# A change to a kernel

A Trainium2 kernel in Tile. Each change is traced through the code before it is run; then its result is given, and at the end why.

## The inputs

From the reference program:

~~~python
D_MODEL = 1024
BATCH = 1
SEQ = 1024
DEPTH = 1
D_CONV = D_MODEL
CONV_A_WIDTH = 3
GDN_HEADS = D_MODEL // 128
HEAD_K = 128
HEAD_V = 128
KEY_DIM = GDN_HEADS * HEAD_K
VAL_DIM = GDN_HEADS * HEAD_V
CONV_QKV_WIDTH = 5
N_DIR = 2
CHUNK = 64
NORM_EPS = 1e-6
L2_EPS = 1e-6
SPLITS = (D_CONV, D_CONV, D_CONV, D_CONV,
          KEY_DIM, KEY_DIM, VAL_DIM, VAL_DIM,
          N_DIR * GDN_HEADS, N_DIR * GDN_HEADS,
          D_MODEL, D_MODEL)
N_IN = sum(SPLITS)
kernel_name = "hybrid_conv_gdn_bidir_adaln"
_drawn_inputs = setup_inputs
def setup_inputs(seed: int = 0) -> dict:
    key = jax.random.key(seed)
    ks = jax.random.split(key, 16)
    f32 = jnp.float32
    x = jax.random.normal(ks[0], (BATCH, SEQ, D_MODEL), f32)
    c = jax.random.normal(ks[1], (BATCH, D_MODEL), f32)
    w_ada = jax.random.normal(ks[2], (DEPTH, D_MODEL, 3 * D_MODEL), f32) * D_MODEL ** -0.5
    b_ada = jax.random.normal(ks[3], (DEPTH, 3 * D_MODEL), f32) * 0.02
    norm_w = 1.0 + 0.01 * jax.random.normal(ks[4], (DEPTH, D_MODEL), f32)
    w_in = jax.random.normal(ks[5], (DEPTH, D_MODEL, N_IN), f32) * D_MODEL ** -0.5
    conv_a_w = jax.random.normal(ks[6], (DEPTH, CONV_A_WIDTH, D_CONV), f32) * CONV_A_WIDTH ** -0.5
    conv_qkv_w = jax.random.normal(ks[7], (DEPTH, CONV_QKV_WIDTH, 2 * KEY_DIM + VAL_DIM), f32) * CONV_QKV_WIDTH ** -0.5
    a_log = jnp.log(jax.random.uniform(ks[8], (DEPTH, N_DIR, GDN_HEADS), f32, 1.0, 16.0))
    dt = jnp.exp(jax.random.uniform(ks[9], (DEPTH, N_DIR, GDN_HEADS), f32,
                                    float(np.log(1e-3)), float(np.log(1e-1))))
    dt_bias = dt + jnp.log(-jnp.expm1(-dt))
    gdn_norm_w = 1.0 + 0.01 * jax.random.normal(ks[10], (DEPTH, HEAD_V), f32)
    w_pa = jax.random.normal(ks[11], (DEPTH, D_CONV, D_MODEL), f32) * D_CONV ** -0.5
    w_pb = jax.random.normal(ks[12], (DEPTH, VAL_DIM, D_MODEL), f32) * VAL_DIM ** -0.5
    w_o = jax.random.normal(ks[13], (DEPTH, D_MODEL, D_MODEL), f32) * D_MODEL ** -0.5
    final_norm_w = 1.0 + 0.01 * jax.random.normal(ks[14], (D_MODEL,), f32)
    return {"x": x, "c": c, "w_ada": w_ada, "b_ada": b_ada, "norm_w": norm_w, "w_in": w_in,
            "conv_a_w": conv_a_w, "conv_qkv_w": conv_qkv_w, "a_log": a_log, "dt_bias": dt_bias,
            "gdn_norm_w": gdn_norm_w, "w_pa": w_pa, "w_pb": w_pb, "w_o": w_o,
            "final_norm_w": final_norm_w}
def setup_inputs(seed=0):
    import zlib
    import numpy as np
    out = dict(_drawn_inputs(seed))
    spreads = {}
    factors = {'norm_w': 5.217, 'gdn_norm_w': 64.0, 'final_norm_w': 33.173, 'a_log': 8.0, 'dt_bias': 8.0}
    for name, (base, spread) in spreads.items():
        noise = np.random.default_rng([zlib.crc32(name.encode()), seed]).standard_normal(out[name].shape)
        drawn = base * np.exp(spread * noise) if base else spread * noise
        out[name] = __import__('jax').numpy.asarray(drawn.astype(out[name].dtype))
    for name, factor in factors.items():
        out[name] = (out[name] * factor).astype(out[name].dtype)
    return out
~~~

## The kernel

This version passes the check below. Parts that the changes do not touch are left out, as marked.

~~~python
from contextlib import ExitStack, contextmanager
import concourse.bass as bass
import concourse.tile as tile
from concourse import mybir
from concourse._compat import with_exitstack
from concourse.masks import make_identity
F32 = mybir.dt.float32
F32R = mybir.dt.float32r
AF = mybir.ActivationFunctionType
ALU = mybir.AluOpType
PSUM = bass.MemoryType.PSUM
DRAM = bass.MemoryType.DRAM
P = 128
T = 1024
KT = 8
H = 8
NC = 8
EPS = 1e-6
NEG = -1.0e30
A_BG, A_CG, A_X, A_Z, Q0, K0, V0, Z0, G_A, G_B = (8 * i for i in range(10))
START = 6
RESERVE = 3
PLAIN = (2, 6)
AHEAD = 5
HOPS = {'same': 0.15, 'other': 0.2, 'from pe': 0.4, 'to pe': 0.35}
ORDER = "x0 b x1 x2 x3 k0 a0 x4 x5 x6 x7 q0 a1 v0 a2 a3 a4 a5 a6 a7".split()
SPLIT = 2
XS = 'apvapvav'
EV = 'vvva'
LW = "gg"
ADA = (0, 1)
LO_POOL = (2, 5)
KORDER = (0, 2, 4, 6, 1, 3, 5, 7)
class Op:
    def __init__(self, engine, issue, cost, extra, table, prio, seq):
        self.engine, self.issue, self.cost, self.extra, self.table = engine, issue, cost, extra, table
        self.key, self.ready, self.left, self.after = (prio, seq), 0.0, 0, []
class Slot:
    def __init__(self):
        self.read, self.write, self.fill = {}, {}, {}
        self.reads, self.writes, self.fills = [], [], []
class Scheduler:
    WINDOW = 3.413
    def __init__(self, pe):
        self.pe, self.t, self.prio, self.seq = pe, 0.0, 2, 0
        self.where, self.count, self.slots = {}, {}, {}
        self.free, self.queue, self.table, self.waiting = {}, {}, None, 0
        self.done, self.held, self.busy = set(), set(), {}
    @contextmanager
    def priority(self, n):
        before, self.prio = self.prio, n
        yield
        self.prio = before
    def hop(self, a, b):
        return HOPS["same" if a == b else "from pe" if a == "pe" else "to pe" if b == "pe" else "other"]
    def after(self, engine, *ends):
        return max((t + self.hop(e, engine) for d in ends for e, t in d.items()), default=0.0)
    def clock(self, columns):
        tick = int(self.t / self.WINDOW)
        self.busy[tick] = self.busy.get(tick, 0) + columns
        return 2265.0 if self.busy.get(tick - 1, 0) > 3060 else 1132.0
    def next_slot(self, pool, tag, bufs):
        return id(pool), tag, self.count.get((id(pool), tag), 0) % bufs
    def place(self, ap, pool, tag, bufs):
        self.where[ap.tensor.name] = self.next_slot(pool, tag, bufs)
        self.count[id(pool), tag] = self.count.get((id(pool), tag), 0) + 1
        return ap
    def parts(self, ap):
        name = ap.tensor.name
        slot = self.where.get(name, name)
        if ap.space == DRAM:
            return [self.slots.setdefault((slot, 0), Slot())]
        p = ap.start_partition() // 32
        return [self.slots.setdefault((slot, i), Slot()) for i in range(p, p + (ap.shape[0] + 31) // 32)]
    def clear(self, slot):
        parts = [self.slots[slot, i] for i in range(4) if (slot, i) in self.slots]
        return not any(s.reads or s.writes or s.fills for s in parts)
# ... lines 78 to 107 left out
        self.free[op.engine] = at + op.cost + load
# ... lines 109 to 152 left out
    def step(self, stream):
        what, a, back = stream[1][0], stream[1][1:], None
        if what == "bank":
            slot = self.next_slot(a[0], "b", 2)
            self.held.add(slot)
            back = self.place(a[0].tile([P, 512], F32, tag="b", name=a[1]), a[0], "b", 2)
        elif what == "tile":
            pool, shape, tag, name, bufs, dtype = a
            back = self.place(pool.tile(shape, dtype, tag=tag, name=name, bufs=bufs), pool, tag, bufs)
# ... lines 162 to 183 left out
    def run(self, streams):
        live = []
        for g in streams:
            g, self.prio = g if isinstance(g, tuple) else (g, 2)
            live.append([g, next(g), self.prio])
        while live or self.waiting:
            again = True
            while again:
                again = False
                for s in list(live):
                    while s[1][0] in ("need", "tile", "free", "mark") and self.ready(*s[1]) is not None:
# ... lines 195 to 215 left out
            else:
                assert engine is not None, "streams wait for each other"
                op = min((op for op in self.queue[engine] if op.ready <= best), key=lambda op: op.key)
                self.queue[engine].remove(op)
                self.issue(op, best)
class Engine:
    def __init__(self, sched, name, engine):
        self._sched, self._name, self._engine = sched, name, engine
# ... lines 224 to 240 left out
    def __getattr__(self, op):
        real = getattr(self._engine, op)
        def call(*args, **kw):
            aps = [x for x in args if isinstance(x, bass.AP)]
            outs = aps[:1] + [kw[k] for k in ("out", "accum_out") if k in kw]
            ins = aps[1:] + [v for k, v in kw.items() if k not in ("out", "accum_out") and isinstance(v, bass.AP)]
            outs = [o for o in outs if o is not None]
            table = next((x for x in args if x in (AF.Silu, AF.Exp, AF.Sigmoid)), None) if self._name == "act" else None
            cost, extra = self.cost(op, outs, ins, dict(enumerate(args), **kw))
            self._sched.record(self._name, lambda: real(*args, **kw), outs, ins, cost, extra, table, op == "memset")
        return call
@with_exitstack
def block(ctx: ExitStack, tc: tile.TileContext, x, cT, wada, wadag, badaT, nwT, win, wab, cva, cvq,
# ... lines 254 to 256 left out
    V, S, G, Q = (Engine(sched, n, e) for n, e in (("dve", nc.vector), ("act", nc.scalar), ("pool", nc.gpsimd),
                                                   ("dma", nc.sync)))
    def pool(name, bufs, **kw):
        return ctx.enter_context(tc.tile_pool(name=name, bufs=bufs, **kw))
# ... lines 261 to 263 left out
    pg = pool("pg", 2, space=PSUM)
    pc = pool("pc", 2, space=PSUM)
    po = pool("po", 2, space=PSUM)
    ident = cp.tile([P, P], F32, name="ident")
    make_identity(nc, ident)
    neg_half = cp.tile([P, 16], F32, name="neg_half")
    G.memset(neg_half, -0.5)
    pos_half = cp.tile([P, 16], F32, name="pos_half")
    G.memset(pos_half, 0.5)
    cvq_t = cp.tile([P, 24, 5], F32, name="cvq_t")
    cva_t = cp.tile([P, 8, 3], F32, name="cva_t")
    gnw_t = cp.tile([P, 1], F32, name="gnw_t")
    sc_t = cp.tile([P, KT], F32, name="sc_t")
    badaT_t = cp.tile([P, 24], F32, name="badaT_t")
    gcol = cp.tile([P, KT], F32, name="gcol")
    one = cp.tile([P, 1], F32, name="one")
    G.memset(one, 1.0)
    sga_d = dr.tile([8, P, T], F32, name="sga_d")
    y_d = dr.tile([8, P, T], F32, name="y_d")
    sgb_d = dr.tile([8, P, T], F32, name="sgb_d")
    yb_d = dr.tile([8, P, T], F32, name="yb_d")
    gr_d = dr.tile([16, T], F32, name="gr_d")
    er_d = dr.tile([16, T], F32, name="er_d")
    m_d = dr.tile([8, P, T], F32, name="m_d")
    def ch(c, w=P):
        return slice(w * c, w * c + w)
    def mm(out, lhsT, rhs, **kw):
        return "matmul", out, (lhsT, rhs), kw
    def tr(out, in_):
        return "transpose", out, (in_, ident), {}
    def get(pl, name, *deps):
        return "bank", pl, name, deps
    def free(ps):
        return "free", ps
    def tile_of(pl, shape, tag, name, bufs, dtype=F32):
        return "tile", pl, shape, tag, name, bufs, dtype
    def urgent():
        return sched.priority(0)
    def kmul(ps, w, k, half):
        wh, wl = (t[:, ch(KORDER.index(k))] for t in w)
        sl = ch(half, 512)
        yield mm(ps, wh, hhi[k][:, sl], start=k == 0, stop=False)
        yield mm(ps, wh, hlo[k][:, sl], start=False, stop=False)
        yield mm(ps, wl, hhi[k][:, sl], start=False, stop=k == KT - 1)
    weights, wanted, early = {}, [], {}
    def product_of(name, half, pl=pp):
        ps = yield get(pl, f"pp_{name}_{half}", weights[name][0])
        for k in range(KT):
            yield from kmul(ps, weights[name], k, half)
        return ps
    def load_weights(pl, src, name, tag="w", spare=None):
        hi = yield tile_of(pl, [P, KT * P], f"{tag}hi", f"wh_{name}", 2, F32R)
        lo = yield tile_of(pl, [P, KT * P], f"{tag}lo", f"wl_{name}", 2, F32R)
        for q in range(2):
            if spare is None:
                raw = yield tile_of(wp, [P, 512], "wraw", f"wr_{name}_{q}", 2)
            else:
                if q == 0:
                    whole = yield staged(spare, f"wr_{name}")
                raw = whole[:, ch(q, 512)]
            with sched.priority(1):
                Q.dma_start(raw, src[:, ch(q, 512)])
                S.activation(hi[:, ch(q, 512)], raw, AF.Copy)
                (G if LW[q] == "g" else V).tensor_tensor(lo[:, ch(q, 512)], raw, hi[:, ch(q, 512)].bitcast(F32), ALU.subtract)
        weights[name] = hi, lo
        yield "mark", ("w", name)
    def loader(i=0, n=None):
        while n is None or i < n:
            yield "need", ("want", i)
            if wanted[i] is None:
                return
            yield from load_weights(wp, *wanted[i])
            i += 1
    def want(src, name):
        wanted.append(None if src is None else (src, name))
        return "mark", ("want", len(wanted) - 1)
    ctx.enter_context(tc.manual_schedule(engines={nc.tensor.engine}))
    gc_ = ctx.enter_context(tc.tile_pool(name="gc", bufs=1))
    hctx = ctx.enter_context(ExitStack())
    hp = hctx.enter_context(tc.tile_pool(name="hp", bufs=1))
    hhi = [hp.tile([P, T], F32R, name=f"hhi{k}") for k in range(4)]
    hlo = [hp.tile([P, T], F32R, name=f"hlo{k}") for k in range(4)]
    def staged(tag, name, dtype=F32):
        return tile_of(hp, [P, T], tag, name, 1, dtype)
    others = {e.engine for e in (nc.vector, nc.scalar, nc.gpsimd, nc.sync)}
    wp = ctx.enter_context(tc.tile_pool(name="wp", bufs=2, side="right"))
    gctx = ctx.enter_context(ExitStack())
    gctx.enter_context(tc.manual_schedule(engines=others))
    maskF = gc_.tile([P, P], F32, name="maskF")
    maskB = gc_.tile([P, P], F32, name="maskB")
# ... lines 354 to 360 left out
    xpads = [gc_.tile([P, T + 4], F32, name=f"xpad{i}") for i in range(2)]
# ... lines 362 to 364 left out
    gcm = gc_.tile([P, 16, NC], F32, name="gcm")
    beta = gc_.tile([P, 16, NC], F32, name="beta")
    exps = gc_.tile([P, 3, 16, NC], F32, name="exps")
    negeg = gc_.tile([P, 16, NC], F32, name="negeg")
    neggc = gc_.tile([P, 16, NC], F32, name="neggc")
    eg, esuf, gl = exps[:, 0], exps[:, 1], exps[:, 2]
    with tc.tile_pool(name="st", bufs=1) as st:
        cT_t = st.tile([P, KT], F32, name="cT_t")
        nw_t = st.tile([P, KT], F32, name="nw_t")
        alog_t = st.tile([P, 16], F32, name="alog_t")
        dtb_t = st.tile([P, 16], F32, name="dtb_t")
# ... lines 376 to 378 left out
        ones = st.tile([P, P], F32, name="ones")
        G.memset(ones, 1.0)
        triF = st.tile([P, P], F32, name="triF")
        triB = st.tile([P, P], F32, name="triB")
# ... lines 383 to 386 left out
        lowh = st.tile([P, P], F32, name="lowh")
        G.affine_select(out=lowh, in_=ones, pattern=[[0, P]], compare_op=ALU.is_ge, fill=0.0,
                        base=63, channel_multiplier=-1)
        triFc = st.tile([P, P], F32, name="triFc")
        triBc = st.tile([P, P], F32, name="triBc")
        sufF = st.tile([P, P], F32, name="sufF")
        sufB = st.tile([P, P], F32, name="sufB")
# ... lines 394 to 397 left out
        selab = st.tile([64, 32], F32, name="selab")
        V.tensor_tensor(selab, ident[0:64, 0:32], ident[0:64, 32:64], ALU.add)
        ea = st.tile([P, 16], F32, name="ea")
        bp1 = st.tile([P, KT], F32, name="bp1")
        ones_c = ones[:, 0:1]
        xnT = st.tile([P, KT, T], F32, name="xnT")
        mod = st.tile([P, 16], F32, name="mod")
        wabr = st.tile([P, KT, 32], F32, name="wabr")
        Q.dma_start(wabr, wab)
        wab1 = st.tile([P, KT, P], F32R, name="wab1")
        wab2 = st.tile([P, KT, P], F32R, name="wab2")
# ... lines 409 to 530 left out
        def first_weights():
            for n, name, spare in ((K0, "k0", "hlo5"), (Q0, "q0", "hhi4"), (V0, "v0", "hlo4")):
                yield "need", name
                yield from load_weights(wp if n == V0 else st, win[n], name, "w" if n == V0 else "f", spare)
            yield want(win[K0 + 1], "k1")
        def outer(names):
            banks = {}
            for k in range(KT):
                for half in range(2):
                    yield "need", ("h", k, half)
                    for pl, name in names:
                        if (name, half) not in banks:
                            yield "need", ("w", name)
                            banks[name, half] = yield get(pl, f"{name}_{half}")
                        yield from kmul(banks[name, half], weights[name], k, half)
            return banks
        def first_products():
            banks = yield from outer(((po, "k0"), (pp, "q0")))
            for i, name in enumerate(("k0", "q0")):
                for half in range(2):
                    S.activation(xpads[i][:, 2 + 512 * half : 514 + 512 * half], banks[name, half], AF.Copy)
                    yield free(banks[name, half])
# ... lines 553 to 569 left out
        def next_products():
            yield "need", "x"
            banks = yield from outer(((pc, "v0"),))
            early["v0"] = [banks["v0", half] for half in range(2)]
            yield want(win[Q0 + 1], "q1")
            yield "need", ("w", "k1")
            early["k1"] = []
            for half in range(2):
                early["k1"].append((yield from product_of("k1", half, po)))
# ... lines 579 to 625 left out
    gp = gctx.enter_context(tc.tile_pool(name="gp", bufs=1, reuse_waits="tile"))
    junk = gp.tile([P, P], F32, name="sqj")
    et = gp.tile([P, 128], F32, name="et")
    def big(tag, name, bufs=1):
        return tile_of(gp, [P, T], tag, name, bufs)
    def conv5(xp, ct, dst):
        V.tensor_scalar(dst, xp[:, 0:T], cvq_t[:, ct, 0:1], None, ALU.mult)
        for j in range(1, 5):
            V.scalar_tensor_tensor(dst, xp[:, j : j + T], cvq_t[:, ct, j : j + 1], dst, ALU.mult, ALU.add)
        S.activation(dst, dst, AF.Silu)
    npad = [0]
    tiles = {}
    def conv(h, name, ct0, tag, bufs, ready=None):
        xp = xpads[npad[0] % 2]
        npad[0] += 1
        for half in range(2):
# ... lines 642 to 646 left out
        dst = yield big(tag, f"{name}T{h}", bufs)
        conv5(xp, ct0 + h, dst)
        tiles[name, h] = dst
        yield "mark", (name, h)
    def activated(name, j, dst_d, func):
        xp = xpads[npad[0] % 2]
        npad[0] += 1
        for half in range(2):
            ps = yield from product_of(f"{name}{j}", half)
            with urgent():
                S.activation(xp[:, 2 + 512 * half : 514 + 512 * half], ps, func)
            yield free(ps)
        Q.dma_start(dst_d[j], xp[:, 2 : T + 2])
    def silu_z(h):
        sz = yield big("tmp", f"sz{h}", 2)
        for half in range(2):
            ps = yield from product_of(f"z{h}", half)
            with urgent():
                S.activation(sz[:, ch(half, 512)], ps, AF.Silu)
            yield free(ps)
        tiles["z", h] = sz
        yield "mark", ("z", h)
    ghead = {}
    def prep_k(h):
        yield ("need", ("k", h))
        if h >= 3:
            yield ("need", ("chain_e", h - 3))
        kT = tiles["k", h]
        kss = yield tile_of(gp, [P, 5, NC], "kss", f"kss{h}", 3)
        cols = yield tile_of(gp, [P, 3, 2, NC], "cols", f"cols{h}", 3)
        D = []
        for d in range(2):
            D.append((yield big(f"D{d}", f"D{d}_{h}", 3)))
            Q.dma_start(D[d], gr_d[8 * d + h : 8 * d + h + 1, :].to_broadcast([P, T]))
        N = []
        for d in range(2):
            N.append((yield big(f"N{d}", f"N{d}_{h}", 3)))
        N3 = [n.rearrange("p (c i) -> p c i", c=NC) for n in N]
        for half in range(2):
            ps = yield get(pg, f"ktp{h}_{half}", kT)
            for cc in range(4):
                yield tr(ps[:, ch(cc)], kT[:, ch(4 * half + cc)])
            for cc in range(4):
                S.activation(junk, ps[:, ch(cc)], AF.Square, accum_out=kss[:, 0, 4 * half + cc : 4 * half + cc + 1])
            yield free(ps)
        V.tensor_scalar(kss[:, 1], kss[:, 0], EPS, None, ALU.add)
        V.reciprocal(kss[:, 2], kss[:, 1])
        G.tensor_tensor(kss[:, 3], kss[:, 1], pos_half[:, 0:8], ALU.pow)
        bk, nbk, wk = cols[:, 0], cols[:, 1], cols[:, 2]
        for d in range(2):
            V.tensor_tensor(bk[:, d], beta[:, 8 * d + h, :], kss[:, 2], ALU.mult)
# ... lines 698 to 705 left out
        for half in range(2):
# ... lines 707 to 717 left out
        E = yield tile_of(gp, [P, 48, 32], "E", f"E{h}", 1)
# ... lines 719 to 739 left out
        for b in range(4):
            Q.dma_start(N3[0][ch(b, 32), :, ch(b, 32)], s2[0, :, b].rearrange("c r k -> r c k"))
        if h:
            yield ("need", ("vb", h - 1))
        Vb = yield tile_of(gp, [P, NC, 32], "Vb", f"Vb{h}", 1)
        Q.dma_start(Vb, s2[1].rearrange("c b r k -> (b r) c k"))
        ghead[h] = dict(kT=kT, A=D, D=D, N=N, N3=N3, Vb=Vb, bk=bk, wk=wk, sk=kss[:, 3])
        yield ("mark", ("pk", h))
        yield ("mark", ("inv", h))
    def prep_q(h):
        yield ("need", ("pk", h))
        yield ("need", ("q", h))
        if h >= 2:
            yield ("need", ("chain_e", h - 2))
        gh = ghead[h]
        kT, D = gh["kT"], gh["D"]
        qT = tiles["q", h]
        qss = yield tile_of(gp, [P, 3, NC], "qss", f"qss{h}", 2)
        qg = [(yield big("qg0", f"qg0_{h}", 2)), qT]
        er = [qg[0], (yield big("er", f"er{h}", 1))]
        for d in range(2):
            Q.dma_start(er[d], er_d[8 * d + h : 8 * d + h + 1, :].to_broadcast([P, T]))
        for half in range(2):
            ps = yield get(pg, f"qk{h}_{half}", kT, qT)
            for cc in range(4):
                c = 4 * half + cc
                yield mm(ps[:, ch(cc)], kT[:, ch(c)], qT[:, ch(c)])
            for d in range(2):
                V.tensor_tensor(D[d][:, ch(half, 512)], ps, D[d][:, ch(half, 512)], ALU.mult)
            yield free(ps)
        for half in range(2):
            ps = yield get(pg, f"qtp{h}_{half}", qT)
            for cc in range(4):
                yield tr(ps[:, ch(cc)], qT[:, ch(4 * half + cc)])
            for cc in range(4):
                S.activation(junk, ps[:, ch(cc)], AF.Square, accum_out=qss[:, 0, 4 * half + cc : 4 * half + cc + 1])
            yield free(ps)
        V.tensor_scalar(qss[:, 1], qss[:, 0], EPS, 128.0, ALU.add, ALU.mult)
        V.reciprocal(qss[:, 1], qss[:, 1])
        for d in range(2):
            V.tensor_tensor(qg[d], qT, er[d], ALU.mult)
        ktok = yield big("ktok", f"ktok{h}", 2)
        for half in range(2):
            ps = yield get(pg, f"ktk{h}_{half}", kT)
            for cc in range(4):
                yield tr(ps[:, ch(cc)], kT[:, ch(4 * half + cc)])
            S.activation(ktok[:, ch(half, 512)], ps, AF.Copy)
            yield free(ps)
        gh.update(qg=qg, qss=qss, ktok=ktok)
        yield ("need", ("v", h))
        if h >= 2:
            yield ("need", ("out", h - 2))
        vp = gh["vp"] = yield big("vp", f"vp{h}", 2)
        vT, sk = tiles["v", h], gh["sk"]
        for half in range(2):
            ps = yield get(pg, f"vtp{h}_{half}", vT)
            for cc in range(4):
                yield tr(ps[:, ch(cc)], vT[:, ch(4 * half + cc)])
            for cc in range(4):
                c = 4 * half + cc
                S.activation(vp[:, ch(c)], ps[:, ch(cc)], AF.Copy, scale=sk[:, c : c + 1])
            yield free(ps)
        yield ("mark", ("pq", h))
# ... lines 803 to 806 left out
        gh = ghead[h]
        N, N3, Vb = (gh[n] for n in ("N", "N3", "Vb"))
# ... lines 809 to 822 left out
        pairs = ((0, 0, 1), (0, 2, 3), (1, 3, 2), (1, 1, 0))
        def t32(d, b):
            if (d, b) in ((0, 2), (1, 1)):
                return T32[ch(b, 32)]
            return T64[ch(b, 32), :, ch(b % 2, 32)]
# ... lines 828 to 875 left out
    def chain(h):
# ... lines 877 to 880 left out
        gh = ghead[h]
        kT, ktok, A, N, bk, wk = (gh[n] for n in ("kT", "ktok", "A", "N", "bk", "wk"))
        qg, qss, vp = gh["qg"], gh["qss"], gh["vp"]
        U = N
# ... lines 885 to 892 left out
        def omul(c, lt, rt):
            first = sum(seen[4 * (c // 4) : 4 * (c // 4) + 4]) == 0
            seen[c] += 1
            return mm(ob[c // 4][:, ch(c % 4)], lt, rt, start=first,
                      stop=seen[c] == (3 if c in (0, NC - 1) else 4), skip_group_check=True)
# ... lines 898 to 938 left out
        for half in range(2):
# ... lines 940 to 952 left out
    def head_out(h):
        yield ("need", ("chain", h))
        yield ("need", ("z", h))
        sz, os_ = tiles["z", h], ghead[h]["vp"]
        for half in range(2):
            ps = yield get(po, f"otp{h}_{half}", os_)
            for cc in range(4):
                yield tr(ps[:, ch(cc)], os_[:, ch(4 * half + cc)])
            V.scalar_tensor_tensor(sz[:, ch(half, 512)], ps, gnw_t[:, 0:1], sz[:, ch(half, 512)], ALU.mult, ALU.mult)
            yield free(ps)
        Q.dma_start(yb_d[h], sz)
        yield ("mark", ("out", h))
    def fill():
        jobs = []
        for h in range(1, H + 1):
            if h > 1 and h < H:
                jobs.append((Q0 + h, f"q{h}", conv(h, "q", 0, "qT", 2), [("chain_e", h - 2)]))
            if h + 1 < H:
                jobs.append((K0 + h + 1, f"k{h + 1}", conv(h + 1, "k", 8, "kT", 3), [("chain_e", h - 2)] if h > 1 else []))
            if h < H:
                jobs.append((V0 + h, f"v{h}", conv(h, "v", 16, "tmp", 2), [("pq", h - 1)]))
            jobs.append((Z0 + h - 1, f"z{h - 1}", silu_z(h - 1), [("out", h - 2)] if h > 1 else []))
        gates = [(G_A + j, f"ga{j}", activated("ga", j, sga_d, AF.Sigmoid), []) for j in range(8)]
        gates += [(G_B + j, f"gb{j}", activated("gb", j, sgb_d, AF.Sigmoid), []) for j in range(PLAIN[0])]
        mains, total = len(jobs), len(gates)
        def choose():
            share = (total - START - RESERVE) * (mains - len(jobs)) / mains + START
            if gates and jobs and total - len(gates) < int(share):
                return gates.pop(0)
            if jobs and (len(gates) <= RESERVE or all(n in sched.done for n in jobs[0][3])):
                return jobs.pop(0)
            return gates.pop(0) if gates else None
        yield from conv(0, "k", 8, "kT", 3, [])
# ... lines 986 to 1000 left out
    V, S, G, Q, PE = nc.vector, nc.scalar, nc.gpsimd, nc.sync, nc.tensor
    def bank(pl, name):
        return pl.tile([P, 512], F32, tag="b", name=name)
    def wtile(src, name):
        hi = wp.tile([P, KT * P], F32R, tag="whi", name=f"wh_{name}")
        lo = wp.tile([P, KT * P], F32R, tag="wlo", name=f"wl_{name}")
        for q in range(2):
            raw = wp.tile([P, 512], F32, tag="wraw", name=f"wr_{name}_{q}")
            Q.dma_start(raw, src[:, ch(q, 512)])
            S.activation(hi[:, ch(q, 512)], raw, AF.Copy)
            G.tensor_tensor(lo[:, ch(q, 512)], raw, hi[:, ch(q, 512)].bitcast(F32), ALU.subtract)
        return hi, lo
    def product(w, mhi, mlo, half, name, order=tuple(range(KT))):
        ps = bank((pp, pg)[half], f"pp_{name}_{half}")
        for i, k in enumerate(order):
            wh, wl = (t[:, ch(i)] for t in w)
            sl = ch(half, 512)
            PE.matmul(ps, wh, mhi[k][:, sl], start=i == 0, stop=False)
            PE.matmul(ps, wh, mlo[k][:, sl], start=False, stop=False)
            PE.matmul(ps, wl, mhi[k][:, sl], start=False, stop=i == KT - 1)
        return ps
    sctx = ExitStack()
    sctx.enter_context(tc.manual_schedule(engines=others))
    bw = sctx.enter_context(tc.tile_pool(name="bw", bufs=1, reuse_waits="tile"))
    hctx2 = ExitStack()
    hxp = hctx2.enter_context(tc.tile_pool(name="hxp", bufs=2, reuse_waits="tile"))
    tctx = ExitStack()
    tp = tctx.enter_context(tc.tile_pool(name="tp", bufs=1, reuse_waits="tile", side="right"))
    SUMS = ("T1", "T2", "T3", "T4")
    hop = {}
    for i, n in enumerate(SUMS):
        hop[n] = [[tp.tile([P, 512], F32R, name=f"{n}{p}{m}") for p in "hl"] for m in range(4)]
    for n, odd, half in (("B11", 0, 0), ("B21", 1, 0), ("B22", 1, 1)):
        hop[n] = [[t[2 * m + odd][:, ch(half, 512)] for t in (hhi, hlo)] for m in range(4)]
    def sums(m):
        t = []
        for k in (2 * m, 2 * m + 1):
            t.append(hxp.tile([P, T], F32, tag="hx", name=f"hx{k}"))
# ... lines 1039 to 1044 left out
        for n, x in zip(SUMS, (b11, b22, b12, b21)):
            hi, lo = hop[n][m]
            S.activation(hi, x, AF.Copy)
            (G if n == "T3" else V).tensor_tensor(lo, x, hi.bitcast(F32), ALU.subtract)
    RHS = {"S2": "T2", "A11": "B11", "S1": "T1", "S3": "T3", "A12": "B21", "A22": "T4", "S4": "B22"}
    BANK = {"S2": pg, "A11": pp, "S1": pc, "S3": pg, "A12": pp, "A22": pg, "S4": pc}
    ADDS = {"S1": ((1, 0), (1, 1), ALU.add), "S2": ("S1", (0, 0), ALU.subtract),
            "S3": ((0, 0), (1, 0), ALU.subtract), "S4": ((0, 1), "S2", ALU.subtract)}
    DST = {"ga": G_A, "gb": G_B, "z": Z0, "bg": A_BG, "ax": A_X, "cg": A_CG, "az": A_Z}
    place, spare = [2], []
    def slots(name):
        i, place[0] = place[0], (place[0] + 1) % 6
        if i > 3:
            return [bw.tile([P, 512], F32R, tag=p, name=f"w{p}{name}", bufs=2) for p in "hl"]
        if i % 2 == 0:
            spare[:] = [wp.tile([P, KT * P], F32R, tag=f"w{p}", name=f"w{p}{name}") for p in ("hi", "lo")]
        return [t[:, ch(i % 2, 512)] for t in spare]
    class Pair:
        def __init__(self, name, j0, consume, place=None):
            self.name, self.consume, self.place = f"{name}{j0}", consume, place
            self.srcs = [win[DST[name] + j0 + b] for b in range(2)]
            self.raw, self.ops, self.banks, self.u = {}, {}, {}, {}
            self.order = {"first": ("A11", "S4", "S2", "A12", "S1", "S3", "A22"),
                          "last": ("S2", "S1", "S3", "A22", "A11", "A12", "S4")}.get(place, tuple(RHS))
        def operand(self, n):
            if n not in self.raw:
                if n in ADDS:
                    x, y, op = ADDS[n]
                    x, y = self.operand(x), self.operand(y)
                    t = bw.tile([P, 512], F32, tag="sum", name=f"{n}_{self.name}", bufs=4)
                    V.tensor_tensor(t, x, y, op)
                    self.raw[n] = t
                else:
                    for b, a in ((1, 0), (1, 1), (0, 0), (0, 1)):
                        t = bw.tile([P, 512], F32, tag="raw", name=f"wr_{self.name}{b}{a}", bufs=8)
# ... lines 1080 to 1082 left out
        def prep(self, n):
            t = self.operand(n if n in ADDS else (int(n[1]) - 1, int(n[2]) - 1))
            hi, lo = slots(f"{n}_{self.name}")
            S.activation(hi, t, AF.Copy)
            G.tensor_tensor(lo, t, hi.bitcast(F32), ALU.subtract)
            self.ops[n] = hi, lo
        def product(self, n):
            pl = po if (self.place, n) in (("first", "S4"), ("last", "A12")) else BANK[n]
            first = pl not in self.banks
            if first:
                self.banks[pl] = bank(pl, f"ps_{self.name}_{n}")
            ps = self.banks[pl]
            hi, lo = self.ops.pop(n)
            for m in range(4):
                mh, ml = hop[RHS[n]][m]
                for i, (w, r) in enumerate(((hi, mh), (hi, ml), (lo, mh))):
                    PE.matmul(ps, w[:, ch(m)], r, start=first and m == i == 0, stop=m == 3 and i == 2,
                              skip_group_check=True)
            self.after(n, ps)
        def temp(self, k, a, b):
            t = self.u[k] = bt.tile([P, 512], F32, tag=k, name=f"{k}_{self.name}", bufs=1)
            if b is None:
                S.activation(t, a, AF.Copy)
            else:
                V.tensor_tensor(t, a, b, ALU.add)
# ... lines 1108 to 1140 left out
    def mixed(name, j0, place):
        seen = [0, 0]
        def full(n, b):
            if (n, b) not in outs:
                outs[n, b] = bt.tile([P, T], F32, tag="out", name=f"{n}{j0 + b}", bufs=4)
            return outs[n, b]
        def consume(b, half, ps, add):
            sl = ch(half, 512)
            x = xpads[b][:, 2 + 512 * half : 514 + 512 * half]
            seen[b] += 1
            if name in ("bg", "cg"):
                dst = x if name == "bg" else full("c", b)[:, sl]
                if add is None:
                    S.activation(dst, ps, AF.Copy)
                else:
                    V.tensor_tensor(dst, ps, add, ALU.add)
                return
            t = ps
            if add is not None or name == "az":
                t = bt.tile([P, 512], F32, tag="tmp", name=f"t_{name}{j0}{b}{half}", bufs=2)
                if add is not None:
                    V.tensor_tensor(t, ps, add, ALU.add)
                    ps = t
                if name == "az":
                    S.activation(t, ps, AF.Silu)
            if name == "ax":
                V.tensor_tensor(x, t, x, ALU.mult)
                if seen[b] == 2:
                    acc = full("a", b)
                    late.extend((acc, b, j0 + b, i) for i in range(3))
                return
            c, a = outs["c", b], outs["a", b]
            V.tensor_tensor(t, t, c[:, sl], ALU.mult)
            V.tensor_tensor(a[:, sl], t, a[:, sl], ALU.mult)
            if seen[b] == 2:
                Q.dma_start(y_d[j0 + b], a)
                del outs["c", b], outs["a", b]
        return Pair(name, j0, consume, place)
    def conv3(acc, b, j, i):
        x, c = xpads[b][:, 1 + i : 1 + i + T], cva_t[:, j, i : i + 1]
        if i:
            V.scalar_tensor_tensor(acc, x, c, acc, ALU.mult, ALU.add)
        else:
            V.tensor_scalar(acc, x, c, None, ALU.mult)
    pairs = [(n, j) for j in range(0, 8, 2) for n in ("bg", "ax", "cg", "az")]
    pairs = [mixed(n, j, {0: "first", len(pairs) - 1: "last"}.get(i)) for i, (n, j) in enumerate(pairs)]
    steps = [(p, n) for p in pairs for n in p.order]
    def gate_block(j, w):
        xp = xpads[j % 2]
        for half in range(2):
            ps = product(w, hhi, hlo, half, f"gb{j}", KORDER)
            S.activation(xp[:, 2 + 512 * half : 514 + 512 * half], ps, AF.Sigmoid)
        Q.dma_start(sgb_d[j], xp[:, 2 : T + 2])
    plain = range(*PLAIN)
    ws = [wtile(win[G_B + plain[0]], f"gb{plain[0]}")]
# ... lines 1196 to 1206 left out
    bt = sctx.enter_context(tc.tile_pool(name="bt", bufs=1, reuse_waits="tile"))
    for i, (p, n) in enumerate(steps):
        if i + AHEAD < len(steps):
            q, k = steps[i + AHEAD]
            q.prep(k)
        p.product(n)
        if late:
            conv3(*late.pop(0))
        if i + 4 == len(steps):
            tctx.close()
            yp = ctx.enter_context(tc.tile_pool(name="yp", bufs=1, reuse_waits="tile", side="right"))
            ws = [wtile(win[G_B + PLAIN[1]], f"gb{PLAIN[1]}")]
    yhi = [yp.tile([P, T], F32R, name=f"yhi{k}") for k in range(KT)]
    ylo = [yp.tile([P, T], F32R, name=f"ylo{k}") for k in range(KT)]
    for j in range(PLAIN[1], 8):
        if j < 7:
            ws.append(wtile(win[G_B + j + 1], f"gb{j + 1}"))
            for k in range(KT):
                Q.dma_start(ylo[k].bitcast(F32), y_d[k])
        else:
            wpas = [wtile(wpa[0], "pa0")]
        if j == 7:
            for k in range(KT):
                S.activation(yhi[k], ylo[k].bitcast(F32), AF.Copy)
                V.tensor_tensor(ylo[k], ylo[k].bitcast(F32), yhi[k].bitcast(F32), ALU.subtract)
        gate_block(j, ws.pop(0))
# ... lines 1233 to 1235 left out
    bp = bctx.enter_context(tc.tile_pool(name="bp", bufs=1, reuse_waits="tile"))
    bhi = [bp.tile([P, T], F32R, name=f"bhi{k}") for k in range(KT)]
    blo = [bp.tile([P, T], F32R, name=f"blo{k}") for k in range(KT)]
    psm = bank(pc, "psg")
    gsum = []
    def gate_column(j):
        PE.matmul(psm[:, j : j + 1], gsum[j], one)
        V.tensor_tensor(gcol[:, j : j + 1], psm[:, j : j + 1], badaT_t[:, 16 + j : 17 + j], ALU.add)
    with tc.tile_pool(name="bs", bufs=2, reuse_waits="tile") as bs:
        for j in range(8):
            with tc.high_priority():
                if j < 7:
                    wpas.append(wtile(wpa[j + 1], f"pa{j + 1}"))
                w = wpas.pop(0)
            Q.dma_start(blo[j].bitcast(F32), yb_d[j])
            wt = bs.tile([P, KT, P], F32, tag="wadag", name=f"wadag{j}", bufs=1)
            Q.dma_start(wt, wadag[j])
            sg = bs.tile([P, T], F32, tag="sg", name=f"sga{j}")
            Q.dma_start(sg, sga_d[j])
            for half in range(2):
                ps = product(w, yhi, ylo, half, f"pa{j}")
                V.tensor_tensor(sg[:, ch(half, 512)], ps, sg[:, ch(half, 512)], ALU.mult)
            Q.dma_start(m_d[j], sg)
            ga = bs.tile([P, P], F32, tag="ga", name=f"ga{j}")
            V.tensor_scalar(ga, wt[:, 0, :], sc_t[:, 0:1], None, ALU.mult)
            for d in range(1, KT):
                V.scalar_tensor_tensor(ga, wt[:, d, :], sc_t[:, d : d + 1], ga, ALU.mult, ALU.add)
            gsum.append(ga)
            if j:
                gate_column(j - 1)
            S.activation(bhi[j], blo[j].bitcast(F32), AF.Copy)
            V.tensor_tensor(blo[j], blo[j].bitcast(F32), bhi[j].bitcast(F32), ALU.subtract)
        gate_column(7)
    mhi, mlo = yhi, ylo
    fp = ctx.enter_context(tc.tile_pool(name="fp", bufs=1, reuse_waits="tile", side="right"))
    wos = [[], []]
    def load_wo(n, k):
        with tc.high_priority():
            raw = wp.tile([P, 512], F32, tag="wraw", name=f"wor{n}_{k}")
            Q.dma_start(raw, wo[:, k, ch(n, 512)])
        if n == 0:
            hi, lo = (fp.tile([P, 512], F32R, name=f"wo{p}{k}") for p in "hl")
        elif k < 4:
            if k % 2 == 0:
                pair[:] = [wp.tile([P, T], F32R, tag=f"w{p}", name=f"wo{p}{k}_1") for p in ("hi", "lo")]
            hi, lo = (t[:, ch(k % 2, 512)] for t in pair)
        else:
            hi, lo = (ep.tile([P, 512], F32R, name=f"wo{p}{k}_1") for p in "hl")
        S.activation(hi, raw, AF.Copy)
        G.tensor_tensor(lo, raw, hi.bitcast(F32), ALU.subtract)
        wos[n].append((hi, lo))
    pair = []
    with tc.tile_pool(name="ms", bufs=2, reuse_waits="tile", side="right") as ms:
        for j in range(8):
            with tc.high_priority():
                w = wtile(wpb[j], f"pb{j}")
            m = ms.tile([P, T], F32, tag="m", name=f"mr{j}")
            Q.dma_start(m, m_d[j])
            sg = ms.tile([P, T], F32, tag="sg", name=f"sgb{j}")
# ... lines 1295 to 1304 left out
    ep = ctx.enter_context(tc.tile_pool(name="ep", bufs=1, reuse_waits="tile"))
    fnw_t = ep.tile([P, T], F32, name="fnw_t")
    nc.scalar.dma_start(fnw_t, fnw.to_broadcast([P, T]))
    gate_b = ep.tile([P, T], F32, name="gate_b")
    for half in range(2):
        ps = bank((pc, po)[half], f"gbc{half}")
# ... lines 1311 to 1314 left out
    y = [ep.tile([P, T], F32, name=f"y{t}") for t in range(8)]
    sso = ep.tile([P, 8, 5], F32, name="sso")
    for t in range(8):
        Q.dma_start(y[t], x[0, ch(t), :])
    def out_product(n, t, lo, hi, pl):
        w = hi - lo
        ps = bank(pl, f"fo{n}_{t}_{lo}")[:, 0:w]
# ... lines 1322 to 1327 left out
        t1 = ep.tile([P, 512], F32, tag="t1", name=f"t1_{n}_{t}_{lo}", bufs=2)[:, 0:w]
# ... lines 1329 to 1348 left out
    yf = ep.tile([P, T], F32, name="yf")
# ... lines 1350 to 1361 left out
    for q, half in ((Q, 0), (nc.scalar, 1)):
# ... lines 1363 to 1365 left out
    def f(name):
        return np.asarray(inputs[name])
    def cols(w, order=tuple(range(8))):
        d, n = w.shape
        blocks = w.reshape(8, P, n // P, P)[list(order)]
        return np.ascontiguousarray(blocks.transpose(2, 1, 0, 3).reshape(n // P, P, 8 * P))
# ... lines 1372 to 1394 left out
def build(nc, arrays, dbg=None, **kw):
    aps = {n: nc.dram_tensor(f"in_{n}", a.shape, mybir.dt.from_np(a.dtype), kind="ExternalInput").ap()
           for n, a in arrays.items()}
    out = nc.dram_tensor("out_0_dram", (1, 1024, 1024), F32, kind="ExternalOutput").ap()
    with tile.TileContext(nc, **kw) as tc:
        block(tc, *aps.values(), out, **({"dbg": dbg} if dbg else {}))
def kernel(**inputs):
    import concourse.bacc as bacc
    from concourse.bass_utils import run_bass_kernel_spmd as _run
    nc = bacc.Bacc("TRN2", target_bir_lowering=False, num_devices=1, dynamic_dma_scratch_size=1024)
    arrays = layout(inputs)
    build(nc, arrays, schedule_with_timeline_sim=True)
    r = _run(nc, [{f"in_{n}": a for n, a in arrays.items()}], core_ids=[0])
    return r.results[0]["out_0_dram"]
~~~

## The check

Each version is built for the chip and then run in the instruction-level simulator with its race detector on. The run must end, and the outputs must be finite and agree with the reference within bounds. A version can fail by a data race, a semaphore race, a deadlock, NaN or inf, wrong values, a read of memory that it has not written, or a refusal by the build. The simulator fills memory that was never written with NaN and refuses most reads of bytes that still belong to an earlier tile. Tile gives a tile its slot at its first write; tiles of one tag take their slots in the order in which the code first writes them, while other ready work may be reordered; a deadlock over slots is found when the kernel is built.

## Change 1, to the kernel above

~~~diff
--- before.py
+++ after.py
@@ -20,7 +20,8 @@
 A_BG, A_CG, A_X, A_Z, Q0, K0, V0, Z0, G_A, G_B = (8 * i for i in range(10))
 START = 6
 RESERVE = 3
-PLAIN = (2, 6)
+PLAIN = (0, 4)
+LAST = 6
 AHEAD = 5
 HOPS = {'same': 0.15, 'other': 0.2, 'from pe': 0.4, 'to pe': 0.35}
 ORDER = "x0 b x1 x2 x3 k0 a0 x4 x5 x6 x7 q0 a1 v0 a2 a3 a4 a5 a6 a7".split()
@@ -672,6 +673,7 @@
         if h >= 3:
             yield ("need", ("chain_e", h - 3))
         kT = tiles["k", h]
+        ktok = yield big("ktok", f"ktok{h}", 3)
         kss = yield tile_of(gp, [P, 5, NC], "kss", f"kss{h}", 3)
         cols = yield tile_of(gp, [P, 3, 2, NC], "cols", f"cols{h}", 3)
         D = []
@@ -686,6 +688,7 @@
             ps = yield get(pg, f"ktp{h}_{half}", kT)
             for cc in range(4):
                 yield tr(ps[:, ch(cc)], kT[:, ch(4 * half + cc)])
+            S.activation(ktok[:, ch(half, 512)], ps, AF.Copy)
             for cc in range(4):
                 S.activation(junk, ps[:, ch(cc)], AF.Square, accum_out=kss[:, 0, 4 * half + cc : 4 * half + cc + 1])
             yield free(ps)
@@ -743,7 +746,7 @@
             yield ("need", ("vb", h - 1))
         Vb = yield tile_of(gp, [P, NC, 32], "Vb", f"Vb{h}", 1)
         Q.dma_start(Vb, s2[1].rearrange("c b r k -> (b r) c k"))
-        ghead[h] = dict(kT=kT, A=D, D=D, N=N, N3=N3, Vb=Vb, bk=bk, wk=wk, sk=kss[:, 3])
+        ghead[h] = dict(kT=kT, ktok=ktok, A=D, D=D, N=N, N3=N3, Vb=Vb, bk=bk, wk=wk, sk=kss[:, 3])
         yield ("mark", ("pk", h))
         yield ("mark", ("inv", h))
     def prep_q(h):
@@ -756,7 +759,10 @@
         qT = tiles["q", h]
         qss = yield tile_of(gp, [P, 3, NC], "qss", f"qss{h}", 2)
         qg = [(yield big("qg0", f"qg0_{h}", 2)), qT]
-        er = [qg[0], (yield big("er", f"er{h}", 1))]
+        if h >= 2:
+            yield ("need", ("out", h - 2))
+        vp = gh["vp"] = yield big("vp", f"vp{h}", 2)
+        er = [qg[0], vp]
         for d in range(2):
             Q.dma_start(er[d], er_d[8 * d + h : 8 * d + h + 1, :].to_broadcast([P, T]))
         for half in range(2):
@@ -778,18 +784,8 @@
         V.reciprocal(qss[:, 1], qss[:, 1])
         for d in range(2):
             V.tensor_tensor(qg[d], qT, er[d], ALU.mult)
-        ktok = yield big("ktok", f"ktok{h}", 2)
-        for half in range(2):
-            ps = yield get(pg, f"ktk{h}_{half}", kT)
-            for cc in range(4):
-                yield tr(ps[:, ch(cc)], kT[:, ch(4 * half + cc)])
-            S.activation(ktok[:, ch(half, 512)], ps, AF.Copy)
-            yield free(ps)
-        gh.update(qg=qg, qss=qss, ktok=ktok)
+        gh.update(qg=qg, qss=qss)
         yield ("need", ("v", h))
-        if h >= 2:
-            yield ("need", ("out", h - 2))
-        vp = gh["vp"] = yield big("vp", f"vp{h}", 2)
         vT, sk = tiles["v", h], gh["sk"]
         for half in range(2):
             ps = yield get(pg, f"vtp{h}_{half}", vT)
@@ -1051,12 +1047,12 @@
     ADDS = {"S1": ((1, 0), (1, 1), ALU.add), "S2": ("S1", (0, 0), ALU.subtract),
             "S3": ((0, 0), (1, 0), ALU.subtract), "S4": ((0, 1), "S2", ALU.subtract)}
     DST = {"ga": G_A, "gb": G_B, "z": Z0, "bg": A_BG, "ax": A_X, "cg": A_CG, "az": A_Z}
-    place, spare = [2], []
+    place, spare = [-7 * (17 + (LAST - PLAIN[1] - 2) // 2) % 6], []
     def slots(name):
         i, place[0] = place[0], (place[0] + 1) % 6
         if i > 3:
             return [bw.tile([P, 512], F32R, tag=p, name=f"w{p}{name}", bufs=2) for p in "hl"]
-        if i % 2 == 0:
+        if i % 2 == 0 or not spare:
             spare[:] = [wp.tile([P, KT * P], F32R, tag=f"w{p}", name=f"w{p}{name}") for p in ("hi", "lo")]
         return [t[:, ch(i % 2, 512)] for t in spare]
     class Pair:
@@ -1182,8 +1178,23 @@
             V.scalar_tensor_tensor(acc, x, c, acc, ALU.mult, ALU.add)
         else:
             V.tensor_scalar(acc, x, c, None, ALU.mult)
+    def stored(name, j0, dst, func, place):
+        parts = {}
+        def consume(b, half, ps, add):
+            if b not in parts:
+                parts[b] = [bt.tile([P, T], F32, tag="out", name=f"{name}{j0 + b}", bufs=4), 0]
+            o = parts[b][0][:, ch(half, 512)]
+            if add is not None:
+                V.tensor_tensor(o, ps, add, ALU.add)
+                ps = o
+            S.activation(o, ps, func)
+            parts[b][1] += 1
+            if parts[b][1] == 2:
+                Q.dma_start(dst[j0 + b], parts[b][0])
+        return Pair(name, j0, consume, place)
     pairs = [(n, j) for j in range(0, 8, 2) for n in ("bg", "ax", "cg", "az")]
-    pairs = [mixed(n, j, {0: "first", len(pairs) - 1: "last"}.get(i)) for i, (n, j) in enumerate(pairs)]
+    pairs = [mixed(n, j, None if i else "first") for i, (n, j) in enumerate(pairs)]
+    pairs += [stored("gb", j, sgb_d, AF.Sigmoid, "last" if j + 2 == LAST else None) for j in range(PLAIN[1], LAST, 2)]
     steps = [(p, n) for p in pairs for n in p.order]
     def gate_block(j, w):
         xp = xpads[j % 2]
@@ -1215,21 +1226,21 @@
         if i + 4 == len(steps):
             tctx.close()
             yp = ctx.enter_context(tc.tile_pool(name="yp", bufs=1, reuse_waits="tile", side="right"))
-            ws = [wtile(win[G_B + PLAIN[1]], f"gb{PLAIN[1]}")]
-    yhi = [yp.tile([P, T], F32R, name=f"yhi{k}") for k in range(KT)]
-    ylo = [yp.tile([P, T], F32R, name=f"ylo{k}") for k in range(KT)]
-    for j in range(PLAIN[1], 8):
-        if j < 7:
-            ws.append(wtile(win[G_B + j + 1], f"gb{j + 1}"))
+            yhi = [yp.tile([P, T], F32R, name=f"yhi{k}") for k in range(KT)]
+            ylo = [yp.tile([P, T], F32R, name=f"ylo{k}") for k in range(KT)]
+            ws = [wtile(win[G_B + j], f"gb{j}") for j in (6, 7)]
             for k in range(KT):
                 Q.dma_start(ylo[k].bitcast(F32), y_d[k])
-        else:
-            wpas = [wtile(wpa[0], "pa0")]
-        if j == 7:
-            for k in range(KT):
-                S.activation(yhi[k], ylo[k].bitcast(F32), AF.Copy)
-                V.tensor_tensor(ylo[k], ylo[k].bitcast(F32), yhi[k].bitcast(F32), ALU.subtract)
-        gate_block(j, ws.pop(0))
+    def split(hi, lo):
+        S.activation(hi, lo.bitcast(F32), AF.Copy)
+        V.tensor_tensor(lo, lo.bitcast(F32), hi.bitcast(F32), ALU.subtract)
+    for k in range(3):
+        split(yhi[k], ylo[k])
+    gate_block(6, ws[0])
+    wpas = [wtile(wpa[0], "pa0")]
+    for k in range(3, KT):
+        split(yhi[k], ylo[k])
+    gate_block(7, ws[1])
     sctx.close()
     hctx.close()
     bctx = ExitStack()
@@ -1241,31 +1252,33 @@
     def gate_column(j):
         PE.matmul(psm[:, j : j + 1], gsum[j], one)
         V.tensor_tensor(gcol[:, j : j + 1], psm[:, j : j + 1], badaT_t[:, 16 + j : 17 + j], ALU.add)
-    with tc.tile_pool(name="bs", bufs=2, reuse_waits="tile") as bs:
+    with tc.tile_pool(name="bs", bufs=2, reuse_waits="tile") as bs, tc.manual_schedule(engines=others):
+        sgs, wts = [], []
+        def fetch(j):
+            sgs.append(bs.tile([P, T], F32, tag="sg", name=f"sga{j}"))
+            Q.dma_start(sgs[j], sga_d[j])
+            wts.append(bs.tile([P, KT, P], F32, tag="wadag", name=f"wadag{j}"))
+            Q.dma_start(wts[j], wadag[j])
+            Q.dma_start(blo[j].bitcast(F32), yb_d[j])
+        fetch(0)
         for j in range(8):
-            with tc.high_priority():
-                if j < 7:
-                    wpas.append(wtile(wpa[j + 1], f"pa{j + 1}"))
-                w = wpas.pop(0)
-            Q.dma_start(blo[j].bitcast(F32), yb_d[j])
-            wt = bs.tile([P, KT, P], F32, tag="wadag", name=f"wadag{j}", bufs=1)
-            Q.dma_start(wt, wadag[j])
-            sg = bs.tile([P, T], F32, tag="sg", name=f"sga{j}")
-            Q.dma_start(sg, sga_d[j])
+            if j < 7:
+                wpas.append(wtile(wpa[j + 1], f"pa{j + 1}"))
+                fetch(j + 1)
+            sg, wt = sgs[j], wts[j]
             for half in range(2):
-                ps = product(w, yhi, ylo, half, f"pa{j}")
+                ps = product(wpas[j], yhi, ylo, half, f"pa{j}")
                 V.tensor_tensor(sg[:, ch(half, 512)], ps, sg[:, ch(half, 512)], ALU.mult)
-            Q.dma_start(m_d[j], sg)
-            ga = bs.tile([P, P], F32, tag="ga", name=f"ga{j}")
-            V.tensor_scalar(ga, wt[:, 0, :], sc_t[:, 0:1], None, ALU.mult)
-            for d in range(1, KT):
-                V.scalar_tensor_tensor(ga, wt[:, d, :], sc_t[:, d : d + 1], ga, ALU.mult, ALU.add)
-            gsum.append(ga)
-            if j:
-                gate_column(j - 1)
-            S.activation(bhi[j], blo[j].bitcast(F32), AF.Copy)
-            V.tensor_tensor(blo[j], blo[j].bitcast(F32), bhi[j].bitcast(F32), ALU.subtract)
-        gate_column(7)
+                if half:
+                    Q.dma_start(m_d[j], sg)
+                    continue
+                ga = bs.tile([P, P], F32, tag="ga", name=f"ga{j}")
+                V.tensor_scalar(ga, wt[:, 0, :], sc_t[:, 0:1], None, ALU.mult)
+                for d in range(1, KT):
+                    V.scalar_tensor_tensor(ga, wt[:, d, :], sc_t[:, d : d + 1], ga, ALU.mult, ALU.add)
+                gsum.append(ga)
+                split(bhi[j], blo[j])
+            gate_column(j)
     mhi, mlo = yhi, ylo
     fp = ctx.enter_context(tc.tile_pool(name="fp", bufs=1, reuse_waits="tile", side="right"))
     wos = [[], []]
~~~

### Trace

1. Hunks in order.
 - Constants: `PLAIN = (0, 4)`, `LAST = 6`.
 - `prep_k`: takes `ktok` (tag `ktok`, 3 slots, was 2) and copies each `ktp` bank into it; `ghead` carries it.
 - `prep_q`: need `("out", h - 2)` and tile `vp` move up; `er[1]` becomes `vp`; tag `er` and the `ktk` transposes go.
 - `slots`: start value, plus `or not spare`.
 - `stored`: new consumer for pair gb4/gb5 on tag `out`; the pair is appended as "last".
 - Tail: `yhi`, `ylo`, both wtiles and the `y_d` loads are emitted at `i + 4 == len(steps)`; `split` and gate blocks 6 and 7 follow.
 - `bs` loop: program order on the other engines, `fetch`, `wadag` at 2 slots, `gate_column(j)` in its own trip.

2. Who writes each `sgb_d[j]`? `fill` takes `range(PLAIN[0])`, now none. `plain` is 0..3, `stored` runs j=4 and writes 4 and 5, and the tail writes 6 and 7. All eight are covered once. The head of the plain loop is partly left out, but it still has four blocks with the same j parity on `xpads`.

3. Can `choose` stall with only eight gates? share = (8-6-3)*f + 6, so at most six gates come first. Two remain, which is `<= RESERVE`, so jobs pop in unchanged order without the `done` test. The older list reaches that state after one more gate (10 minus 7 is 3). Gates write `sga_d` and mark nothing that a head needs. The end of `fill` is left out, so how it emits the needs stays unseen.

4. Is `ktok` free when `prep_k(h)` fills it? Trips 0, 1 and 2 use fresh slots. Trip 3 reuses head 0's, after `("need", ("chain_e", h - 3))`; trip 7 reuses head 4's. The removed code reused head h-2's slot after `chain_e` of h-2, with the reader being the same `chain`. Middle lines of `chain` are left out, but Tile's release of the old tile also depends on every accessor. The copy reads `ps` before `yield free(ps)`, and all 1024 columns are written over two halves. The source is the same `tr(ps, kT...)`; part of `prep_k` between the two old places is left out, and no printed line there writes `kT`.

5. Does `er[1] = vp` get clobbered? A DMA writes `vp`, then `V.tensor_tensor(qg[d], qT, er[d], ALU.mult)` reads it at d=1, then `S.activation(vp[:, ch(c)], ...)` overwrites it. The d=0 product writes `qg0`; d=1 writes `qT` in place, after d=0 has read it. The WAR between Vector and Scalar is on one tile, and Tile tracks it. The `qtp` transposes read raw `qT` and are emitted before that write. Closed.

6. Does the earlier `need ("out", h-2)` make a cycle? At h=2 it wants `out` 0, hence `chain` 0 and z0. Jobs run q1?, k2, v1, z0, q2: with h=1 there is no q job, giving k2, v1, z0, then q2, k3, v2, z1. `prep_q(2)` has already passed `("q", 2)`, which follows z0. For h=7, q7 follows z5 likewise. Between the old and new places no mark is given and no bank stays held, so nobody can be waiting on the moved part. `vp(h)` reuses the slot of `vp(h-2)`, whose last readers, the `otp` transposes, precede the `out` mark. Closed.

7. Space in `gp`: `ktok` gains 4096 bytes per partition, and `er` (1 x 4096) goes. Net zero.

8. `slots` by hand: -7*17 = -119, mod 6 = 1. Prep 0 has i=1 with `spare` empty, so a tile is made and its second half used; the unused half is never read. Preps 1 and 2 take slots 2 and 3 on a second tile, and 3 and 4 take `bw`. At i=0, prep 5 takes slot 0 in the first tile's buffer, whose reader `p.product(0)` comes later in the code. Does Scalar then block itself? That matmul needs operands already prepped and banks evacuated by earlier ops, so PE proceeds and releases the tile. In mid-run, prep i+5 at slot 0 follows steps i-1 and i in the same way. There are 119 preps; the last lands on slot 5.

9. The tail: 17 pairs give 119 steps, and the branch fires at i=115, after product 115. The last tiles hold steps 113/114 and 115/116; 117/118 are in `bw`. gb6 takes the buffer of 113/114, already consumed in emission. gb7 takes that of 115/116, so its Scalar copy waits for product 116, emitted one trip later. Can 116 wait for that copy? It is A11 on `pp`, with operands prepped by i=111 and the bank last evacuated by earlier instructions. No cycle. Gpsimd's `lo` is the same. `wraw` for gb7 waits only for the gb6 splits.

10. `tctx.close()` frees T1..T4. The "last" order is S2, S1, S3, A22 (steps 112..115), then A11, A12, S4 on B11, B21, B22 from `hhi`. So no T tile is read after 115. `yp` is 16 x 4096 = 64 KiB, and `tp` was 32 x 2048 = 64 KiB.

11. Are `y_d[6]` and `y_d[7]` written before their load is emitted? az6 is pair 15, steps 105..111; its second-half consumer issues `Q.dma_start(y_d[j0 + b], a)`. Part of `after` is left out, but no product of az6 remains after 111. The DRAM tile carries the read-after-write dependency, so same-queue issue order is not relied upon.

12. `stored`: tag `out` has 4 slots; c and a for two blocks fill them, and their last readers precede gb4's writes. `V.tensor_tensor(o, ps, add, ALU.add)` uses the same operand kinds as `mixed`. Two halves complete a tile before its DMA. `win` columns use the same `KORDER` arrangement for every pair.

13. Splits: `split(yhi[k], ylo[k])` covers 0..2 and 3..7, all before `product(wpas[0], yhi, ylo...)`. pa0 takes gb6's buffers after gate 6; pa1 takes gb7's after gate 7.

14. `bs` loop in strict order. Trip 0: fetch 0, pa1, fetch 1. Trip j: pa(j+1) waits for product j-1, already emitted; sg(j+1) waits for the `m_d[j-1]` store, earlier on the queue; wadag(j+1) waits for `ga` of j-1. Trip 7 fetches nothing. `ga` precedes its matmul, and the Vector add follows it; `ga(j)` reuses j-2's. No cycle. Columns of `psm` share a bank: `first_mm` clears bits, not data, as the Trainium skill's page "PSUM — Partial Sum Buffer" says, and each column is one complete matmul. Same-bank PE and Vector access is serialized by Tile.

15. Space in `bs`: wadag adds 4 KiB, giving 17 KiB beside `bp`, `yp` and `wp`. The later `ms` phase carries `fp` (32 KiB) plus `ms` in its place, so the peak is not here.

16. Weighing: no fault follows from the printed lines. The riskiest access is gb7's copy into the buffer still owed to product 116; it is closed by `p.product(n)` of trip 116 needing nothing emitted later. The residual risk lies in left-out lines of `fill`, `chain` and `after`. The forecast is a pass.

Verdict before the run: it passes the check (chance of passing: 87 in 100).

### Result

The version passed the check. It also gave the right result on a Trainium2 chip.

## Why change 1 passed

A near version deadlocked:

~~~text
DeadlockException: Deadlock detected!
Tile wl_gb7_10826 (needed by I-10827, InstDMACopy from kernel.py::1002) is waiting for a slot of tag 'wlo' of pool 'wp' (bufs=2); all of that tag's slots are held by wl_gb6_10818, wloS4_gb4_10755.
If the tiles on a line above must be live at the same time, raise bufs= for their tag or give some of them another tag.
  line 1416, in kernel: build(nc, arrays, schedule_with_timeline_sim=True)
  line 1409, in build: with tile.TileContext(nc, **kw) as tc:
~~~

From that version to this one (the hunks that bear on the fault; 6 others are left out):

~~~diff
--- before.py
+++ after.py
@@ -999,5 +1002,5 @@
         lo = wp.tile([P, KT * P], F32R, tag="wlo", name=f"wl_{name}")
         for q in range(2):
-            raw = lo[:, ch(q, 512)].bitcast(F32)
+            raw = wp.tile([P, 512], F32, tag="wraw", name=f"wr_{name}_{q}")
             Q.dma_start(raw, src[:, ch(q, 512)])
             S.activation(hi[:, ch(q, 512)], raw, AF.Copy)
@@ -1045,10 +1048,10 @@
             "S3": ((0, 0), (1, 0), ALU.subtract), "S4": ((0, 1), "S2", ALU.subtract)}
     DST = {"ga": G_A, "gb": G_B, "z": Z0, "bg": A_BG, "ax": A_X, "cg": A_CG, "az": A_Z}
-    place, spare = [2], []
+    place, spare = [-7 * (17 + (LAST - PLAIN[1] - 2) // 2) % 6], []
     def slots(name):
         i, place[0] = place[0], (place[0] + 1) % 6
         if i > 3:
             return [bw.tile([P, 512], F32R, tag=p, name=f"w{p}{name}", bufs=2) for p in "hl"]
-        if i % 2 == 0:
+        if i % 2 == 0 or not spare:
             spare[:] = [wp.tile([P, KT * P], F32R, tag=f"w{p}", name=f"w{p}{name}") for p in ("hi", "lo")]
         return [t[:, ch(i % 2, 512)] for t in spare]
~~~

The fragile place is the tail after `tctx.close()`. At `i + 4 == len(steps)` (i=115), `wtile` for gb6 and gb7 needs two `whi`/`wlo` slots while products 116 to 118 are still to be emitted.

What keeps it right is the start value `[-7 * (17 + (LAST - PLAIN[1] - 2) // 2) % 6]`, here 1. Preps 115 and 116 then share the last `wp` tile, and 117 and 118 land in `bw`. gb7 waits only for product 116. The old kernel had 16 pairs, and the same arithmetic gives its `[2]`.

The near version kept `[2]` with 17 pairs. Prep 118 falls on (2+118) % 6 = 0, so the last pair's S4 takes a fresh `wp` tile. The message names exactly that holder: `wloS4_gb4` beside `wl_gb6`. gb7 had to wait for product 118.

The message does not print the closing edge. Likely 118 needs an evacuation queued on Scalar behind gb7's copy; `after` is left out. The waiter is a DMA because `raw` was then `lo` itself; `wraw` changes that, and `wraw` alone with `[2]` was not run.

The message shows the slots held; that a slot stays held until its tile's last accessor is done is how Tile releases a tile, as step 4 says.

The trace in hindsight. Step 9 decided it, on step 8's start value of 1: steps 115/116 share the last tile and gb7 waits for product 116 alone. 

Step 8 did not say that the formula restores the old phase, 16 pairs giving 2 and 17 giving 1.

Step 3 rested on the unseen end of `fill`, step 4 on `chain`, and steps 9 and 11 on `after`. Step 12's claim that `win` uses one `KORDER` arrangement rested on the left-out `layout`.

The result settles the doubts about the build and values for this version, including the moved `out` need and the `er`/`vp` sharing. The chip run also gave the right result.

To carry over. When a change adds steps to a loop that rotates tiles through a fixed cycle, recount which slot the last preps land on. Then check whether later tiles of the same tag, requested before those steps are emitted, must wait for them.
